# A change to a kernel

A Trainium2 kernel in Tile. Each change is traced through the code before it is run; then its result is given, and at the end why.

## The reference

~~~python
import math
import jax, jax.numpy as jnp
from jax import lax
import numpy as np
D_MODEL = 2048
BATCH = 1
SEQ = 256
DEPTH = 2
MIX_WIDTH = D_MODEL
GLA_HEADS = 8
GLA_DV = (MIX_WIDTH // 2) // GLA_HEADS
GLA_DK = GLA_DV // 2
GLA_GATE_RANK = 16
GLA_GATE_TAU = 16.0
GLA_CHUNK = 64
SB_HEADS = 8
SB_DH = (MIX_WIDTH // 2) // SB_HEADS
SB_BLOCK = 128
D_FF = 4 * D_MODEL
EPS = 1e-6
COL_SIZES = (
    GLA_HEADS * GLA_DK,
    GLA_HEADS * GLA_DK,
    GLA_HEADS * GLA_DV,
    GLA_HEADS * GLA_DV,
    GLA_GATE_RANK,
    SB_HEADS * SB_DH,
    SB_HEADS * SB_DH,
    SB_HEADS * SB_DH,
)
D_IN = sum(COL_SIZES)
COL_SPLITS = tuple(int(v) for v in np.cumsum(COL_SIZES)[:-1])
kernel_name = "hybrid_gla_stickbreaking_parallel_heads"
def rms_norm(x, g):
    xf = x.astype(jnp.float32)
    y = xf * lax.rsqrt(jnp.mean(xf * xf, axis=-1, keepdims=True) + EPS)
    return (y * g.astype(jnp.float32)).astype(x.dtype)
def split_heads(t, n_heads):
    b, s, _ = t.shape
    return t.reshape(b, s, n_heads, -1).transpose(0, 2, 1, 3)
def gla_chunked(q, k, v, log_a):
    b_, h_, t_, dk = q.shape
    dv = v.shape[-1]
    n = t_ // GLA_CHUNK
    f32 = jnp.float32
    q = q.astype(f32).reshape(b_, h_, n, GLA_CHUNK, dk) * (dk ** -0.5)
    k = k.astype(f32).reshape(b_, h_, n, GLA_CHUNK, dk)
    v = v.astype(f32).reshape(b_, h_, n, GLA_CHUNK, dv)
    g = log_a.astype(f32).reshape(b_, h_, n, GLA_CHUNK, dk)
    bcum = jnp.cumsum(g, axis=3)
    b_last = bcum[:, :, :, -1:, :]
    q_e = q * jnp.exp(bcum)
    k_e = k * jnp.exp(-bcum)
    causal = jnp.tril(jnp.ones((GLA_CHUNK, GLA_CHUNK), dtype=bool))
    scores = jnp.einsum('bhncd,bhnsd->bhncs', q_e, k_e)
    scores = jnp.where(causal, scores, 0.0)
    o_intra = jnp.einsum('bhncs,bhnse->bhnce', scores, v)
    k_dec = k * jnp.exp(b_last - bcum)
    u = jnp.einsum('bhncd,bhnce->bhnde', k_dec, v)
    decay = jnp.exp(b_last[:, :, :, 0, :])
    def step(state, inp):
        d, uu = inp
        return d[..., None] * state + uu, state
    s0 = jnp.zeros((b_, h_, dk, dv), f32)
    _, s_prev = lax.scan(step, s0, (jnp.moveaxis(decay, 2, 0), jnp.moveaxis(u, 2, 0)))
    s_prev = jnp.moveaxis(s_prev, 0, 2)
    o_inter = jnp.einsum('bhncd,bhnde->bhnce', q_e, s_prev)
    return (o_intra + o_inter).reshape(b_, h_, t_, dv)
def stick_breaking_attention(q, k, v):
    b_, h_, t_, d = q.shape
    n_blocks = t_ // SB_BLOCK
    qf = q.astype(jnp.float32)
    kf = k.astype(jnp.float32)
    vf = v.astype(jnp.float32)
    scale = 1.0 / math.sqrt(d)
    key_pos = jnp.arange(t_)
    def one_block(i):
        start = i * SB_BLOCK
        qb = lax.dynamic_slice_in_dim(qf, start, SB_BLOCK, axis=2)
        z = jnp.einsum('bhqd,bhkd->bhqk', qb, kf) * scale
        q_pos = start + jnp.arange(SB_BLOCK)
        mask = key_pos[None, :] < q_pos[:, None]
        log_beta = jax.nn.log_sigmoid(z)
        log_1m = jnp.where(mask, jax.nn.log_sigmoid(-z), 0.0)
        suffix = lax.cumsum(log_1m, axis=3, reverse=True) - log_1m
        a = jnp.where(mask, jnp.exp(log_beta + suffix), 0.0)
        return jnp.einsum('bhqk,bhkd->bhqd', a, vf)
    out = lax.map(one_block, jnp.arange(n_blocks))
    return jnp.moveaxis(out, 0, 2).reshape(b_, h_, t_, d)
def hybrid_layer(x, attn_norm, w_in, w_gate_up, b_gate, gla_out_norm,
                 sb_q_norm, sb_k_norm, sb_out_norm, w_o, mlp_norm, w_up, w_down):
    b_, s_, _ = x.shape
    h = rms_norm(x, attn_norm)
    proj = jnp.einsum('bsd,de->bse', h, w_in)
    g_q, g_k, g_v, g_gate, g_lr, s_q, s_k, s_v = jnp.split(proj, COL_SPLITS, axis=-1)
    gate_logits = jnp.einsum('bsr,re->bse', g_lr, w_gate_up) + b_gate
    log_a = jax.nn.log_sigmoid(gate_logits.astype(jnp.float32)) / GLA_GATE_TAU
    o_gla = gla_chunked(split_heads(g_q, GLA_HEADS), split_heads(g_k, GLA_HEADS),
                        split_heads(g_v, GLA_HEADS), split_heads(log_a, GLA_HEADS))
    o_gla = rms_norm(o_gla.transpose(0, 2, 1, 3), gla_out_norm).astype(x.dtype)
    o_gla = o_gla * jax.nn.silu(g_gate.reshape(b_, s_, GLA_HEADS, GLA_DV))
    o_gla = o_gla.reshape(b_, s_, GLA_HEADS * GLA_DV)
    sq = rms_norm(split_heads(s_q, SB_HEADS), sb_q_norm)
    sk = rms_norm(split_heads(s_k, SB_HEADS), sb_k_norm)
    o_sb = stick_breaking_attention(sq, sk, split_heads(s_v, SB_HEADS))
    o_sb = rms_norm(o_sb.transpose(0, 2, 1, 3), sb_out_norm).astype(x.dtype)
    o_sb = o_sb.reshape(b_, s_, SB_HEADS * SB_DH)
    mixed = jnp.concatenate([o_gla, o_sb], axis=-1)
    x = x + jnp.einsum('bse,ed->bsd', mixed, w_o)
    hm = rms_norm(x, mlp_norm)
    up = jnp.square(jax.nn.relu(jnp.einsum('bsd,df->bsf', hm, w_up)))
    return x + jnp.einsum('bsf,fd->bsd', up, w_down)
def setup_inputs(seed: int = 0) -> dict:
    key = jax.random.key(seed)
    ks = jax.random.split(key, 16)
    f32 = jnp.float32
    nrm = lambda k, shape, s: jax.random.normal(k, shape, f32) * s
    gain = lambda k, shape: 1.0 + 0.02 * jax.random.normal(k, shape, f32)
    return {
        "x": jax.random.normal(ks[0], (BATCH, SEQ, D_MODEL), f32),
        "attn_norm": gain(ks[1], (DEPTH, D_MODEL)),
        "w_in": nrm(ks[2], (DEPTH, D_MODEL, D_IN), D_MODEL ** -0.5),
        "w_gate_up": nrm(ks[3], (DEPTH, GLA_GATE_RANK, GLA_HEADS * GLA_DK), GLA_GATE_RANK ** -0.5),
        "b_gate": nrm(ks[4], (DEPTH, GLA_HEADS * GLA_DK), 0.1),
        "gla_out_norm": gain(ks[5], (DEPTH, GLA_DV)),
        "sb_q_norm": gain(ks[6], (DEPTH, SB_DH)),
        "sb_k_norm": gain(ks[7], (DEPTH, SB_DH)),
        "sb_out_norm": gain(ks[8], (DEPTH, SB_DH)),
        "w_o": nrm(ks[9], (DEPTH, MIX_WIDTH, D_MODEL), MIX_WIDTH ** -0.5),
        "mlp_norm": gain(ks[10], (DEPTH, D_MODEL)),
        "w_up": nrm(ks[11], (DEPTH, D_MODEL, D_FF), D_MODEL ** -0.5),
        "w_down": nrm(ks[12], (DEPTH, D_FF, D_MODEL), D_FF ** -0.5),
    }
def reference(x, attn_norm, w_in, w_gate_up, b_gate, gla_out_norm, sb_q_norm,
              sb_k_norm, sb_out_norm, w_o, mlp_norm, w_up, w_down):
    for l in range(DEPTH):
        x = hybrid_layer(x, attn_norm[l], w_in[l], w_gate_up[l], b_gate[l], gla_out_norm[l],
                         sb_q_norm[l], sb_k_norm[l], sb_out_norm[l], w_o[l],
                         mlp_norm[l], w_up[l], w_down[l])
    return x
_drawn_inputs = setup_inputs
def setup_inputs(seed=0):
    import zlib
    import numpy as np
    out = dict(_drawn_inputs(seed))
    spreads = {}
    factors = {'b_gate': 2.973,
     'gla_out_norm': 6.064,
     'sb_q_norm': 7.746,
     'sb_k_norm': 8.0,
     'sb_out_norm': 3.82}
    for name, (base, spread) in spreads.items():
        noise = np.random.default_rng([zlib.crc32(name.encode()), seed]).standard_normal(out[name].shape)
        drawn = base * np.exp(spread * noise) if base else spread * noise
        out[name] = __import__('jax').numpy.asarray(drawn.astype(out[name].dtype))
    for name, factor in factors.items():
        out[name] = (out[name] * factor).astype(out[name].dtype)
    return out
~~~

## The kernel

This version passes the check below. Parts that the changes do not touch are left out, as marked.

~~~python
import heapq
import math
from contextlib import ExitStack, nullcontext
import concourse.bass as bass
import concourse.tile as tile
from concourse import mybir
from concourse._compat import with_exitstack
from concourse.masks import make_identity
F32 = mybir.dt.float32
F32R = mybir.dt.float32r
BF16 = mybir.dt.bfloat16
AF = mybir.ActivationFunctionType
ALU = mybir.AluOpType
AX = mybir.AxisListType
P = 128
EPS = 1e-6
WARM0, WARM1, WARM2, WARM3 = 10, 2, 3, 1
T2 = 5
NORMS = 4
EARLY = 0.0
# ... lines 21 to 41 stand in the diff
KEPT = tuple(i for i in FASTO if i not in FASTO0)
NEAR = {(l, c): 3.5 for l in range(2) for c in (1024, 1280, 1536, 1792, 2048, 2560)}
SOON = (("k", 0),)
ACTS = 17
MM, TR, V2, V1, A2, A1 = 0.227, 0.108, 1.15, 0.61, 1.0, 0.55
LAND, ADD = 7.0, 6.0
RING, LOWS, ADDS, RAWS = 5, 4, 2, 5
NX = {"sxh": len(FASTU), "sx": max(len(FASTD), len(FASTO))}
DEPTH = 2
D = 2048
T = 256
NT = T // P
KT = D // P
DFF = 4 * D
H = 8
DK = 64
DV = 128
CHUNK = 64
RANK = 16
GATE_TAU = 16.0
NEG = -1e30
C_GQ, C_GK, C_GV, C_GG = 0, 512, 1024, 2048
C_LR = 3072
C_SQ, C_SK, C_SV = 3088, 4112, 5136
class Plan:
    GAP = 0.06
    SAME = {"DVE": 0.115, "ACT": 0.06}
    CALM = 0.5
    class Hold:
        def __init__(self, kind):
            self.kind = kind
            self.m = None
            self.left = 0
# ... lines 75 to 88 left out
    def flat(deps):
        out = []
        for d in deps:
            out.extend(Plan.flat(d) if isinstance(d, (list, tuple)) else [d])
# ... lines 93 to 100 left out
    def take(self, kind, piece):
        hold = Plan.Hold(kind)
        piece.takes.append(hold)
        return hold
    def release(self, hold, *pieces):
        for p in Plan.flat(pieces):
            p.frees.append(hold)
            hold.left += 1
    def run(self, stock):
# ... lines 110 to 136 left out
        free = dict.fromkeys(("PE", "SP", "POOL", "DVE", "ACT", "NONE"), 0.0)
        left = {p: len(p.deps) for p in self.pieces}
        at = dict.fromkeys(self.pieces, 0.0)
        ready = {"DVE": [], "ACT": [], "NONE": [], "APART": []}
        pool = {k: list(v) for k, v in stock.items()}
        order, events, count = [], [], 0
# ... lines 143 to 162 left out
        while events:
# ... lines 164 to 174 left out
            for e in free:
# ... lines 176 to 186 left out
                order.append(p)
# ... lines 188 to 207 left out
        assert len(order) == len(self.pieces)
        for p in order:
# ... lines 210 to 230 left out
):
# ... lines 232 to 241 left out
    wpool = ctx.enter_context(tc.tile_pool(name="weights", bufs=3, side="right"))
# ... lines 243 to 246 left out
    def open_scope(space, **want):
# ... lines 248 to 250 left out
        for key, bufs in want.items():
            pools[key] = es.enter_context(
                tc.tile_pool(
                    name=nm(key), bufs=bufs, reuse_waits="tile",
# ... lines 255 to 258 left out
    def act_tile(dt, shape=(P, 4, T)):
        return apool.tile(list(shape), dt, tag="act", name=nm("act"))
# ... lines 261 to 267 left out
    MLP = ("whi5", "dlo", "sxh", "sx", "ts", "raw2")
    MANUAL = {mybir.EngineType.PE, mybir.EngineType.DVE, mybir.EngineType.Activation}
    def tmp(tag, shape, dt=F32, bufs=2):
        pool = pools["att"] if tag in ATT else pools["mlp"] if tag in MLP else tpool
        return pool.tile(list(shape), dt, tag=tag, name=nm(tag), bufs=bufs)
# ... lines 273 to 288 left out
    def new_kdz():
        kdz["t"] = tmp("kdz", [P, 3, 512], bufs=1)
        nc.gpsimd.memset(kdz["t"], 0.0)
    def build_constants(holds):
        for key, shape, dt in (
            ("ident16", (P, P), BF16), ("mask16", (P, P), BF16), ("tri", (P, P), F32R),
            ("nones", (P, P), F32R), ("gmask", (P, CHUNK), F32), ("reset", (P, T), F32),
        ):
            kc[key] = tmp(key, shape, dt, bufs=1)
# ... lines 298 to 306 left out
        tri_f, nones_f = (t2_tile(hold)[:, :P] for hold in holds)
# ... lines 308 to 328 left out
        kc["lrT"] = tmp("lrT", [RANK + 1, T], bufs=1)
# ... lines 330 to 335 left out
    def load_gains(b, srcs, hold=None, queue=nc.sync):
        r = 0
        graw[b] = t2_tile(hold)[: (NA, NB)[b], :P]
        for key, src, n in srcs:
# ... lines 340 to 342 left out
            cols[key] = (b, r, n)
# ... lines 344 to 349 left out
    def gain(key, l, k=0):
        b, r0, n = cols[key]
        c = r0 + l * n + k
        return gcol[b][:, c : c + 1]
    def load_gate_up(l):
        kc["wg"] = tmp("wg", [RANK + 1, 512], bufs=1)
# ... lines 356 to 358 left out
    def load_small(hold):
        load_gains(1, (
            ("sq", sb_q_norm, 1), ("sk", sb_k_norm, 1), ("mlp", mlp_norm, KT),
            ("gla", gla_out_norm, 1), ("so", sb_out_norm, 1),
        ), hold)
    def finish_small():
        turn_gains(1)
        rq, rk = cols["sq"][1], cols["sk"][1]
# ... lines 367 to 376 left out
            c = n * 512 + i * w
            nc.sync.dma_start(xb[n][:, :, i * w : (i + 1) * w], xv[:, :, c : c + w])
    clock = [0]
    held = []
    newest = {}
    def after(n, fn):
        held.append((clock[0] + n, fn))
    def tick():
        clock[0] += 1
        due = [h for h in held if h[0] <= clock[0]]
        for h in due:
            held.remove(h)
        with ExitStack() as es:
            for ins in newest.values():
                es.enter_context(tc.issue_after(ins))
            for h in due:
                h[1]()
    def inv_rms_parts(ss, n, width, own=None):
        y, t = own or (stat(n), stat(n))
        def mean():
            nc.vector.tensor_scalar(ss, ss, 1.0 / width, EPS, ALU.mult, ALU.add)
        def root():
            nc.scalar.activation(y, ss, AF.Ln)
            nc.scalar.activation(y, y, AF.Exp, scale=-0.5)
        def step():
            nc.vector.tensor_tensor(t, y, y, ALU.mult)
            nc.vector.scalar_tensor_tensor(t, t, -0.5, ss, ALU.mult, ALU.mult)
            nc.vector.scalar_tensor_tensor(y, t, 1.5, y, ALU.add, ALU.mult)
        return y, (mean, root, step)
    class Operand:
        def __init__(self, key):
            self.key = key
            self.t = {}
# ... lines 410 to 415 stand in the diff
        def parts(self, k):
            t = self.t[k // 2]
            return t[:, k % 2, 0, :], t[:, k % 2, 1, :]
        def both(self, k):
            return self.t[k // 2][:, k % 2].rearrange("p a t -> p (a t)")
    def keeps(op, i):
        return op.key == "hT" or op.key == "mixed" and i in KEPT
# ... lines 423 to 429 stand in the diff
        todo = []
        def sums():
            a11, a21, a12, a22 = (t[:, k, r * P : (r + 1) * P] for k in range(2) for r in range(2))
            n = 4 if keep else 3
            e.append(t2_tile(hold)[:, : n * P].rearrange("p (k c) -> p k c", c=P))
            s = e[0][:, 3, :] if keep else a21
            nc.vector.tensor_tensor(s, a21, a22, ALU.subtract)
            nc.vector.tensor_tensor(e[0][:, 0, :], a11, s, ALU.subtract)
            nc.vector.tensor_tensor(
                e[0][:, 1:3, :], t.rearrange("p k (r c) -> p k r c", c=P)[:, 1],
                e[0][:, :1, :].to_broadcast([P, 2, P]), ALU.subtract,
            )
# ... lines 442 to 448 stand in the diff
                        op.fourth[i] = tmp("sx", [P, 3, 2, P], F32R, bufs=NX["sx"])[:, :1]
                    else:
                        if "t" not in op.fourth:
                            op.fourth["t"] = act_tile(F32R, (P, 4, 2, P))
                        op.fourth[i] = op.fourth["t"][:, f : f + 1]
                    todo.append((op.fourth[i], e[0][:, 3:]))
            if i not in op.t:
                todo.append((op.pair(i), t))
            for d, src in todo:
                nc.scalar.activation(d[:, :, 0, :], src, AF.Copy)
        def low():
            for d, src in todo:
                nc.vector.tensor_tensor(d[:, :, 1, :], src, f32(d[:, :, 0, :]), ALU.subtract)
        return sums, high, low
    def operand_parts(op, n, h2, key, l, place):
        i = 2 * n + h2
        got = []
        def turn():
            pt = place()
            for j in range(2):
                for tt in range(NT):
                    c = (2 * h2 + j) * P
                    nc.tensor.transpose(
                        pt[:, j * T + tt * P : j * T + (tt + 1) * P],
                        xb[n][:, tt, c : c + P], ident,
                    )
            got.extend((pt[:, j * T : (j + 1) * T], gain(key, l, 2 * i + j)) for j in range(2))
        def high():
            d = op.pair(i)
            for j, (src, g) in enumerate(got):
                his.append(
                    nc.scalar.activation(d[:, j, 0, :], src, AF.Copy, scale=g).ins
# ... lines 481 to 494 left out
    def norm_operand(op, n, key, l, between=None):
        both = [operand_parts(op, n, h2, key, l, ps_tile) for h2 in range(2)]
        got = None
        for h2, (turn, high, low, scaled) in enumerate(both):
# ... lines 499 to 504 left out
            if i in FASTR:
                k = FASTR.index(i)
                if k % 2 == 0:
                    turned0["t"] = act_tile(F32, (P, 2, 2, T))
# ... lines 509 to 523 left out
    def weight_loads(w2d, r0, c0, kt, width, fine=False, halves=1):
        raw = wpool.tile([P, kt, 2048 // kt], F32, tag="raw", name=nm("raw"))
        src = w2d[r0 : r0 + kt * P, c0 : c0 + width].rearrange("(k p) n -> p k n", p=P)
        step = 1 if fine else kt // halves
        def issue(s):
            nc.sync.dma_start(raw[:, s : s + step, :width], src[:, s : s + step, :])
        return raw, [lambda s=s: issue(s) for s in range(0, kt, step)]
    def weight_parts(w2d, r0, c0, kt, width, fine=False, halves=1, order=lambda k: None,
                     begun=None):
        full = 2048 // kt
        raw, loads = begun or weight_loads(w2d, r0, c0, kt, width, fine, halves)
        for issue in loads:
            issue()
        for s in range(2):
# ... lines 538 to 541 left out
            for q in range(0, hk, step):
                r = raw[:, s * hk + q : s * hk + q + step, :width]
                h = hi[:, q : q + step, :width]
                dep = order(s * hk + q)
# ... lines 546 to 552 left out
    def first_unit(op, w2d, c0, width, hooks, order, ahead):
        acc = [new_bank(m) for m in (5, 7)]
        for i in range(4):
            def prep(i):
                return list(weight_parts(
                    w2d, 4 * i * P, c0, 4, width, halves=2, order=lambda k: order(i, k),
# ... lines 559 to 580 left out
    hT = Operand("hT")
# ... lines 582 to 591 left out
    begun = weight_parts(
        w_in[0], 0, C_GV, 4, 512, fine=True, order=lambda k: his[max(1, k)],
# ... lines 594 to 599 left out
    parts0 = [norm_operand(hT, 0, "attn", 0, begin)]
# ... lines 601 to 603 left out
    def next_x(n):
        load_x(n)
        with tc.issue_after(st["mm"]):
            norm_operand(hT, n, "attn", 0)
# ... lines 608 to 610 left out
        after((3, 5, 6, 7)[n], lambda n=n: norm_squares(n, ssq_first))
    u0 = first_unit(
        hT, w_in[0], C_GV, 512, hooks,
        lambda i, k: his[4 * i + 3], parts0,
    )
    gv0 = act_tile(F32, (P, NT, 512))
# ... lines 617 to 620 left out
    add, aside, take, release = plan.add, plan.aside, plan.take, plan.release
# ... lines 622 to 625 left out
    count = {"load": 0, "high": 0}
# ... lines 627 to 632 left out
        before = got[-DEEP[kind]] if len(got) >= DEEP[kind] else []
# ... lines 634 to 642 left out
    def full_tile():
        return lazy(lambda: act_tile(F32, (P, NT, 512)))
    def combine(dst, a, b, op=ALU.add):
        nc.vector.tensor_tensor(dst, a, b, op)
    def vector(dst, a, b, *deps, op=ALU.add):
        return add("DVE", V1, lambda: combine(dst(), a(), b(), op), *deps)
    def squares(n, ss):
        p = add("ACT", 2 * A1, lambda: norm_squares(n, ss(), hold), x_done[n])
        hold = take("t2", p)
        release(hold, p)
        return p
    def norm_end(ss, *deps):
        box = {}
        def total():
            tot = stat(NT)
            box["rr"], box["parts"] = inv_rms_parts(tot, NT, D)
            nc.vector.tensor_reduce(tot, ss(), AX.X, ALU.add)
            box["parts"][0]()
        a = add("DVE", 0.3, total, *deps)
        b = add("ACT", 0.6, lambda: box["parts"][1](), a)
        box["done"] = add("DVE", 0.4, lambda: box["parts"][2](), b)
        return box
    class Unit:
        def __init__(self, l, kind, q=0, n2=0):
            self.l, self.kind, self.q, self.n2 = l, kind, q, n2
        def at(self, *key):
            return (self.kind, self.q, self.n2) == key
    def unit_order(u):
        for key in ((u.l, u.kind, u.q, u.n2), (u.l, u.kind, u.n2), (u.l, u.kind), (u.kind, u.n2), u.kind):
            if key in UNITS:
                return UNITS[key]
    def seeded(u):
        if u.kind not in ("o", "down"):
            return ()
        for key in ((u.l, u.kind, u.q, u.n2), (u.kind, u.q, u.n2), (u.kind, u.n2), u.kind):
# ... lines 678 to 683 stand in the diff
        return added(u, j) and j in (unit_order(u)[0][0], unit_order(u)[0][-1])
    def step_banks(u, j, is_fast):
        if added(u, j) and not by_columns(u, j):
            return ((2, 4, 3, 8),) * 2
        return ((2, 3), (5, 7), (1, 6), (4,)) if is_fast else ((2, 4), (3, 8))
    def weights(u, i):
        if u.kind == "o":
            src = w_o[u.l][2 * i * P : (2 * i + 2) * P, u.n2 * 1024 : (u.n2 + 1) * 1024]
        elif u.kind == "up":
            c0 = u.q * 2048 + u.n2 * 1024
            src = w_up[u.l][2 * i * P : (2 * i + 2) * P, c0 : c0 + 1024]
        elif u.kind in ROWS:
            c0 = {"iv": C_SV, "ik": C_SK, "qk": C_GQ, "sq": C_SQ}[u.kind]
            src = w_in[u.l + 1][2 * i * P : (2 * i + 2) * P, c0 : c0 + 1024]
        else:
            r0 = u.q * 2048 + 2 * i * P
            src = w_down[u.l][r0 : r0 + 2 * P, u.n2 * 1024 : (u.n2 + 1) * 1024]
        return src.rearrange("(k p) n -> p k n", p=P)
    def raw_tile(kind):
        if kind == "r":
            return tmp("raw2", [P, 2, 1024], bufs=2)
        return wpool.tile([P, 2, 1024], F32, tag="raw", name=nm("raw"))
    def load(u, i):
        box = []
        kind = "r" if count["load"] % RAWS >= 3 else "w"
        count["load"] += 1
        def fn():
            box.append(raw_tile(kind))
            dst, src = box[0], weights(u, i)
            if by_columns(u, i):
                for c in range(2):
                    nc.sync.dma_start(
                        dst[:, c, :].rearrange("p (k n) -> p k n", k=2),
                        src[:, :, c * 512 : (c + 1) * 512],
                    )
            else:
                nc.sync.dma_start(dst, src)
        before, readers = slot(kind)
        piece = add("SP", 2.9, fn, opened["mlp"] if kind == "r" else [], lag=LAND)
        piece.after = before
        return (lambda: box[0]), piece, readers
    def parts(src, readers, deps, n=2, by_dma=False, view=None, cols=None):
        box = {}
        kind = "p"
# ... lines 728 to 735 left out
        before, users = slot(kind)
        def high():
            box["h"] = (
                tmp("whi5", [P, 2, 512], F32R, bufs=1) if kind == "q"
# ... lines 740 to 745 left out
        def negated():
            box["l"] = tmp("dlo", [P, 2, 512], F32R, bufs=ADDS)
# ... lines 748 to 767 left out
    def steps(u, op, j, is_fast, r, ld, readers):
# ... lines 769 to 796 left out
        def first():
            box["13"] = tmp("ts", [P, 2, 512], bufs=1)
# ... lines 799 to 816 left out
        ]
    def block_of(n2, m):
        c, tt = divmod((2, 4, 3, 8).index(m), NT)
        return xb[2 * n2 + c][:, tt, :]
    def seed(n2, m):
        def fn():
            banks[m] = new_bank(m)
            nc.scalar.activation(banks[m], block_of(n2, m), AF.Copy)
        return add("ACT", A1, fn, free[m], x_done.get(2 * n2 + (m in (3, 8)), []))
    def product(m, blocks, box, begin, end, on_seed):
        if begin and not on_seed:
            banks[m] = new_bank(m)
        begin = begin and not on_seed
        for i, (a, c) in enumerate(blocks):
            ah, al = a()
            h, lo = box["h"][:, c], box["l"][:, c]
            o = banks[m]
            nc.tensor.matmul(o, ah, h, start=begin and i == 0, stop=False, skip_group_check=on_seed)
            nc.tensor.matmul(o, ah, lo, start=False, stop=False, skip_group_check=on_seed)
            nc.tensor.matmul(o, al, h, start=False, stop=end and i + 1 == len(blocks), skip_group_check=on_seed)
    def bk(m):
        return lambda: banks[m]
    def made(op, i, get, tag, first, *source):
        box, holds = [], []
        is_fast = i in sums_of(op)
        def part(k):
            if not box:
                box.extend(forms(op, i, get(), tag, holds[0] if holds else None))
            box[k]()
        e = add("DVE", 1.05, lambda: part(0), first) if is_fast else first
        b = add(
            "ACT", A1 * (2 if is_fast else 1), lambda: part(1), e,
            opened["mlp"] if is_fast and tag else [],
# ... lines 850 to 855 stand in the diff
        if is_fast:
            holds.append(take("t2", e))
        for hold in (*holds, *source):
            release(hold, low)
        return e, low
    def turned(n, h2, m, op, key, l, tag):
        turn, high, low, scaled = operand_parts(op, n, h2, key, l, lambda: new_bank(m))
        i = 2 * n + h2
        a = add("PE", 4 * TR, turn, x_done[n], free[m])
        if i in sums_of(op):
            box = []
            b = add("ACT", A1, lambda: box.append(scaled(hold=hold)), a)
            hold = take("t2", b)
            free[m] = [b]
            return made(op, i, lambda: box[0], tag, b, hold)[1]
        b = add("ACT", A1, high, a)
        op.holds["t", i] = take("act", b)
        c = add("DVE", 1.0, low, b)
        free[m] = [b, c]
        return c
    def down_tail(u):
        end = u.kind == "down" and u.q == 3 and u.l + 1 == DEPTH
        n2 = u.n2
        x11, x21, x12, x22 = (
            (lambda ap=xb[2 * n2 + c][:, tt, :]: ap) for c in range(2) for tt in range(2)
        )
        box = {}
        def dw():
            return box["w"]
        def copy():
            box["w"] = t2_tile(box["hold"])
            nc.scalar.activation(box["w"], banks[1], AF.Copy)
        def sums(p, seeds):
            if len(seeds) == 4:
# ... lines 890 to 894 left out
                box["hold"] = take("t2", w)
# ... lines 896 to 904 left out
            box["hold"] = take("t2", c)
# ... lines 906 to 910 left out
            if 3 not in seeds and 8 not in seeds:
                right = xb[2 * n2 + 1]
# ... lines 913 to 931 left out
        def store(c, tt):
            if end:
                n = 2 * n2 + c
                nc.sync.dma_start(ov[:, tt, n * 512 : (n + 1) * 512], xb[n][:, tt, :])
        def half(c, p):
            got = []
            for tt, (m, dst) in enumerate((((2, x11), (4, x21)), ((3, x12), (8, x22)))[c]):
                turn = m == 4 and "minus" in box
                before = [box["s"][2 * c + tt]] + [box["s"][3]] * turn if "minus" in box else (
                    box["s"][2 * c + tt] if end and n2 else []
                )
                def fn(m=m, dst=dst, tt=tt, turn=turn):
                    combine(dst(), banks[m], dst(), ALU.subtract if turn else ALU.add)
                    if n2:
# ... lines 946 to 948 left out
                if end and not n2:
                    add("NONE", 0.0, lambda tt=tt: store(c, tt), *got[-2:])
            x_done[2 * n2 + c] = got
        return sums, half, None
    def up_tail(u):
        box = {}
        into = u.kind not in ROWS
        norm = R[u.l]["up"] if into else R[u.l + 1]["in"]
        holds = {}
        def y(h, tt):
            return lambda: box[h][:, tt, :]
        def copy():
            box[0], box[1] = act_tile(F32, (P, NT, 512)), act_tile(F32, (P, NT, 512))
            nc.scalar.activation(box[0][:, 0, :], banks[1], AF.Copy)
        def new_dw():
            box["w"] = t2_tile(box["hold"])
            combine(box["w"], banks[6], box[0][:, 0, :], ALU.subtract)
        def sums(p, seeds):
            c = add("ACT", A1, copy, p[1])
            holds.update((h, take("act", c)) for h in range(2))
            w = add("DVE", V1, new_dw, c, p[6])
            box["hold"] = take("t2", w)
            a = vector(y(1, 0), bk(5), lambda: box["w"], w, p[5])
            b = vector(y(0, 1), bk(7), lambda: box["w"], w, p[7])
            d = vector(y(1, 1), bk(5), y(0, 1), b, p[5])
            release(box["hold"], a, b)
            free.update({1: [c], 6: [w], 5: [a, d], 7: [b]})
            box["s"] = (c, b, a, d)
        def half(h, p):
            box["r", h] = []
            for tt, m in enumerate(((2, 4), (3, 8))[h]):
                minus = ALU.subtract if (h, tt) == (0, 1) else ALU.add
                before = [box["s"][2 * h + tt]] + [box["s"][3]] * ((h, tt) == (0, 1))
                a = vector(y(h, tt), bk(m), y(h, tt), p[m], before, op=minus)
                free[m] = [a]
                def relu(tt=tt):
                    nc.scalar.activation(
                        box[h][:, tt, :], box[h][:, tt, :],
                        AF.Relu if into else AF.Copy, scale=norm["rr"][:, tt : tt + 1],
                    )
                box["r", h].append(add("ACT", A1, relu, a, norm["done"]))
            if not into:
# ... lines 991 to 996 stand in the diff
                    for j in range(2):
                        for tt in range(NT):
                            c = (2 * i + j) * P
                            nc.tensor.transpose(
                                pt[:, j * T + tt * P : j * T + (tt + 1) * P],
                                box[h][:, tt, c : c + P], ident,
                            )
                def square(i=i):
                    box["t", h, i] = t2_tile(box["hold", h, i], (P, 2, T))
                    nc.scalar.activation(
                        box["t", h, i].rearrange("p j t -> p (j t)"),
                        box["p", h, i], AF.Square,
                    )
                a = add("PE", 4 * TR, turn_one, box["r", h], free[m])
                release(holds[h], a)
                sq = add("ACT", A1, square, a, box.get("sq"))
                box["hold", h, i] = take("t2", sq)
                box["sq"] = sq
                free[m] = [sq]
                pair = 4 * u.n2 + 2 * h + i
                done["down", u.q, pair] = made(
                    op, pair, lambda i=i: box["t", h, i], "sx", sq, box["hold", h, i]
                )[1]
        return sums, half, turn
    def big_unit(u, was, tail, after_tail):
        order, quick, _ = unit_order(u)
        op = {"o": mixed, "up": hm, "down": up.get((u.l, u.q)), **dict.fromkeys(ROWS, hN)}[u.kind]
        final = u.kind in ("down", "o") and u.n2 == 1 or u.at("up", 3, 1)
        of_pair, uses = {j: 0 for j in order}, []
        for j in order:
            uses.append(step_banks(u, j, j in quick)[of_pair[j]])
# ... lines 1028 to 1034 stand in the diff
            (box, h, lo, users), prods = next(running[j])
            ready = done.get((u.kind if u.kind not in ROWS else "in", u.q, j))
            for m, blocks in prods:
                begin, end = m not in begun, last_use[m] == k
                begun.add(m)
                on_seed = m in seeded(u)
                if begin and on_seed:
                    seeds[m] = seed(u.n2, m)
                p[m] = add(
                    "PE", 3 * MM * len(blocks),
                    lambda a=(m, blocks, box, begin, end, on_seed): product(*a),
                    h, lo, ready, (seeds[m] if on_seed else free[m]) if begin else [],
                )
                for tile_users in users:
# ... lines 1049 to 1054 stand in the diff
            if k < 2 and was and was.kind == "up":
                after_tail[2](k)
            if k < 2 and was and was.kind == "o":
                n = 2 * was.n2 + k
                for h2 in range(2):
                    done["up", 0, 2 * n + h2] = turned(
                        n, h2, ((5, 7), (1, 6))[k][h2], hm, "mlp", u.l, "sxh"
                    )
            if 0 <= u.l < DEPTH - 1 and k < 2 and (u.at("down", 3, 1) or u.kind == ROWS[0]):
                n = k + 2 * (u.kind == ROWS[0])
                for h2 in range(2):
                    done["in", 0, 2 * n + h2] = turned(
                        n, h2, ((5, 7), (1, 6))[k][h2], hN, "attn", u.l + 1, "sxh"
                    )
            if k == max(last_use[m] for m in (5, 7, 1, 6)):
                tail[0](p, seeds)
            for c, ms in enumerate(((2, 4), (3, 8))):
                if k == max(last_use[m] for m in ms):
                    tail[1](c, p)
    def narrow(l, c0, w, ms):
        from_lr = w % P
        per = 8 if w == 256 else 4
        lds = []
        for i in range(KT // per):
            box = []
            def fn(i=i, box=box):
                box.append(raw_tile("w").rearrange("p a (b n) -> p (a b) n", b=per // 2))
                rows = w_in[l][per * i * P : per * (i + 1) * P]
                nc.sync.dma_start(
                    box[0][:, :, : w - from_lr],
                    rows[:, c0 : c0 + w - from_lr].rearrange("(k p) n -> p k n", p=P),
                )
                if from_lr:
# ... lines 1088 to 1110 left out
        for g, (raw, ld, readers) in enumerate(lds):
            for s in range(2):
                box, h, lo, users = parts(
                    lambda s=s, raw=raw: raw[0][:, hk * s : hk * (s + 1), :w],
                    readers, ld, view=view, cols=hk * w,
                )
                for i in range(hk):
                    k = per * g + hk * s + i
                    for tt, m in enumerate(ms):
# ... lines 1120 to 1126 left out
                        if (c0, k % 2) == (C_GG + 512, 1):
                            release(op.holds["t", k // 2], p[tt])
# ... lines 1129 to 1139 left out
    def into_bank(length, fn, *deps):
# ... lines 1141 to 1145 left out
        box["hold"] = take("bank", p)
# ... lines 1147 to 1160 left out
    def norm_tile(key, hold, n):
        tile_ = spool.tile([P, 8], F32, tag=f"{key}{hold.m}", name=nm("st"), bufs=1)
# ... lines 1163 to 1179 left out
    def heads_norm(core, rows, w, *deps):
# ... lines 1181 to 1184 left out
        for i, (row, dep) in enumerate(rows):
            hold = Plan.Hold("t2")
            sq = lazy(lambda hold=hold: t2_tile(hold))
            def square(row=row, sq=sq):
                nc.scalar.activation(sq()[:, :w], row(), AF.Square)
            def total(i=i, sq=sq):
                nc.vector.tensor_reduce(
                    ss()[:, i * nh : (i + 1) * nh],
                    sq()[:, :w].rearrange("p (h d) -> p h d", d=P), AX.X, ALU.add,
# ... lines 1194 to 1228 left out
    def scores(qT, kT, h, *deps):
# ... lines 1230 to 1246 left out
        def begin():
            z["a"], z["b"] = (new_bank(hold.m) for hold in z["holds"])
# ... lines 1249 to 1251 left out
        z["holds"] = [take("bank", first), take("bank", first)]
# ... lines 1253 to 1256 left out
        def absolute():
            a = z["ha"] = tmp("ha", [P, W], bufs=1)
# ... lines 1259 to 1268 left out
        def high():
            z["hh"] = tmp("hh", [P, W], F32R, bufs=1)
            nc.scalar.activation(z["hh"], z["ha"], AF.Copy)
        def low():
            z["hl"] = tmp("hl", [P, W], F32R, bufs=1)
# ... lines 1274 to 1285 left out
        def weigh():
            A = z["hA"] = tmp("hA", [P, W], bufs=1)
# ... lines 1288 to 1297 left out
        for hold in z["holds"]:
# ... lines 1299 to 1326 left out
    def to_operand(op, i, o, gcol, turn_in, *deps, sums=False):
# ... lines 1328 to 1346 left out
        if sums:
            b = add("ACT", 0.68, scaled, a)
            box["hold"] = take("t2", b)
            done_with(hold, b)
            done["o", 0, i] = made(op, i, lambda: box["t"], "sx", b, box["hold"])[1]
            return a
        b = add("ACT", 0.68, high, a)
        op.holds["t", i] = take("act", b)
# ... lines 1355 to 1358 left out
    def attend(l):
# ... lines 1360 to 1374 left out
        small_hold = take("t2", o) if l == 0 else None
# ... lines 1376 to 1379 left out
        spare = [take("t2", consts) for _ in range(2)]
# ... lines 1381 to 1387 left out
        holds = {}
        if l == 0:
# ... lines 1390 to 1393 left out
            def gains():
                nc.vector.tensor_copy(gcol[1], pg()[:, :NB])
                rq, rk = cols["sq"][1], cols["sk"][1]
# ... lines 1397 to 1407 left out
        def copies(dst, ms, p, c, w, hold_key, *deps):
            out, prev = [], []
            for tt, m in enumerate(ms):
# ... lines 1411 to 1414 left out
                if tt == 0 and hold_key:
                    holds[hold_key] = take("act", a)
# ... lines 1417 to 1423 left out
        qT = [lazy(lambda: act_tile(F32)) for _ in range(2)]
        kT = [lazy(lambda: act_tile(F32)) for _ in range(2)]
        turns = {}
        def turn_heads(key, nat, nat_hold, c, w, dst, h0, scale, deps, *more):
            muls = heads_norm(add if key in SOON and l == 0 else core, rows(nat, c, w, deps), w, *more)
            for i in range(0, w // P, 2):
                a, b = heads_turn(nat, c // P + i, dst, h0 + i, scale, muls, R["small"])
                if (key, "hold") not in turns:
                    turns[key, "hold"] = take("act", b)
                elif (key, "prev") in turns:
                    b.deps += turns[key, "prev"]
                turns[key, "prev"] = [b]
                turns[key, h0 + i] = b
                release(nat_hold, a)
        gq = lambda: gqk[:, l : l + 1]
        def keys_queries(g, *more):
            src, ready, hold = natural["ik", g]
            turn_heads(("k", g), src, hold, 0, 512, kT[g], 0, None, ready, *more)
            src, ready, hold = natural["sq", g]
            turn_heads(("q", g), src, hold, 0, 512, qT[g], 0, gq, ready, *more)
        def head_group(g):
            first = {}
            for hp in range(2):
                h = 2 * hp
                vsrc, vready, vhold = natural["iv", g]
# ... lines 1449 to 1451 left out
                for key in ("q", "k"):
                    release(turns[(key, g), "hold"], f)
                a, po, hold = sb_out(A, vsrc, h, e, vready)
                release(vhold, a)
                o = lazy(lambda: tmp("on", [P, 512], bufs=2))
                b, muls = normed(po, hold, o, a, was_used.get(("on", hp), []))
                was_used["on", hp] = [
                    to_operand(mixed, 4 + 2 * g + hp, o, lambda: gain("so", l), into_bank, muls)
# ... lines 1460 to 1477 left out
        def gates(b, *deps):
# ... lines 1479 to 1487 left out
            def logs():
                if b == 0:
                    got["e"] = [tmp("eg", [P, 4, T], bufs=3) for _ in range(3)]
                    got["dec"] = tmp("dec", [P, 4, 4], bufs=1)
# ... lines 1492 to 1526 left out
            box["ha"] = take("t2", c)
# ... lines 1528 to 1530 left out
            box["hc"] = take("t2", c)
# ... lines 1532 to 1549 left out
        def gla_ready(gate_done, *deps):
            src, ready, nat_hold = natural["qk", 0]
            for b in range(2):
# ... lines 1553 to 1555 left out
                def zero(b=b, box=box):
                    z = got["z", b] = act_tile(F32, (P, 2, 2, T))
# ... lines 1558 to 1566 left out
                holds["z", b] = take("act", zp)
# ... lines 1568 to 1570 left out
            src, ready, nat_hold = natural["qk", 1]
            got["ke"], got["kd"] = lazy(lambda: act_tile(F32)), lazy(lambda: tmp("kd", [P, 4, T], bufs=1))
            prev = []
            for b in range(2):
# ... lines 1575 to 1580 left out
                if b == 0:
                    holds["ke"] = take("act", c)
# ... lines 1583 to 1603 left out
        def gla_pair(e, v, vc, *deps):
# ... lines 1605 to 1630 left out
            def carry():
                S = box["S"] = tmp("S", [P, 3, P], bufs=2)
# ... lines 1633 to 1655 left out
            box["hold"] = take("t2", x)
# ... lines 1657 to 1679 left out
            release(holds["z", e // 2], a)
            release(holds["ke"], c)
            if e % 2 == 0:
                ons["t", e // 2] = lazy(lambda: act_tile(F32, (P, 2, 512)))
# ... lines 1684 to 1686 left out
            if e % 2 == 0:
                ons["hold", e // 2] = take("act", b)
# ... lines 1689 to 1691 left out
        def gate(g, y, done_of, hold):
# ... lines 1693 to 1716 left out
            for hp in range(2):
# ... lines 1718 to 1730 left out
                release(ohold, to_operand(
                    mixed, e, o, lambda: gain("gla", l), into((5, 7)[hp]), a, sums=e in FASTO
                ))
        vt = {}
        if l == 0:
            v0 = lazy(lambda: tmp("v4", [P, NT, 512], bufs=2))
# ... lines 1737 to 1749 left out
        for (kind, g), bs in zip(kinds, ms):
            p = narrow(l, c0[kind] + 512 * g, wide.get(kind, 512), bs)
            if kind == "va":
                def low_rank(tt, m):
                    if tt == 0:
                        got["lr"] = tmp("lr", [P, NT, RANK], bufs=1)
# ... lines 1756 to 1762 left out
                vn = lazy(lambda: tmp("v4", [P, NT, 512], bufs=2))
# ... lines 1764 to 1783 left out
            elif kind == "gv":
                vg = lazy(lambda: tmp("v4", [P, NT, 512], bufs=2))
# ... lines 1786 to 1791 left out
            else:
# ... lines 1793 to 1796 left out
                if g == 0:
                    close = add("NONE", 0.0, lambda: open_scope("sbuf", mlp=1), using["att"])
                    opened["mlp"] = [close]
                    for _ in range(4):
                        take("bank", close)
                gate(g, gt, gg, holds["gg", g])
    R = {l: {} for l in range(DEPTH)}
    R["small"] = []
    mixed = hm = None
    up = {}
    before = [add("PE", 12 * MM, None) for _ in range(5)]
# ... lines 1808 to 1810 left out
    for i in range(8):
        hT.holds["t", i] = kept()
    turned_holds = [kept() for _ in range((len(FASTR) + 1) // 2)]
# ... lines 1814 to 1821 left out
    hN = hT
    for k, i in enumerate(FASTR):
        e, done["in", 0, i] = made(hT, i, lambda i=i: turned0[i], "sxh", before[-2])
        release(turned_holds[k // 2], e)
    def run_units(units, was):
        after_tail = None
        for u in units:
            tail = (down_tail if u.kind in ("o", "down") else up_tail)(u)
# ... lines 1830 to 1833 left out
            if u.at("o", 0, 1):
                ss = lazy(new_ssq)
                R[u.l]["up"] = norm_end(ss, [squares(n, ss) for n in range(4)])
            if u.at("down", 3, 1) and u.l + 1 < DEPTH:
                ss = lazy(new_ssq)
                R[u.l + 1]["in"] = norm_end(ss, [squares(n, ss) for n in range(4)])
    run_units([Unit(-1, k) for k in ROWS], None)
    for l in range(DEPTH):
        mixed, hm = Operand("mixed"), Operand("hm")
# ... lines 1843 to 1846 left out
        units = [Unit(l, "o", 0, n2) for n2 in range(2)]
        units += [Unit(l, k, q, n2) for q in range(4) for k in ("up", "down") for n2 in range(2)]
        if l + 1 < DEPTH:
            hN = Operand("hT")
            units += [Unit(l, k) for k in ROWS]
# ... lines 1852 to 1885 left out
~~~

## The check

Each version is built for the chip and then run in the instruction-level simulator with its race detector on. The run must end, and the outputs must be finite and agree with the reference within bounds. A version can fail by a data race, a semaphore race, a deadlock, NaN or inf, wrong values, a read of memory that it has not written, or a refusal by the build. The simulator fills memory that was never written with NaN and refuses most reads of bytes that still belong to an earlier tile. Tile gives a tile its slot at its first write; tiles of one tag take their slots in the order in which the code first writes them, while other ready work may be reordered; a deadlock over slots is found when the kernel is built.

## Change 1, to the kernel above

~~~diff
--- before.py
+++ after.py
@@ -21,21 +21,25 @@
 ROWS = ("iv", "qk", "ik", "sq")
 BIG = ("up", "down") + ROWS
 UNITS = {
-    "up": ([0, 1, 0, 1, 3, 1, 1, 3, 2, 2, 3, 3, 4, 4, 5, 5, 5, 5, 6, 6, 6, 6, 7, 7], (1, 3, 5, 6), (2, 7)),
-    "down": ([0, 1, 0, 1, 3, 1, 1, 3, 2, 2, 3, 3, 4, 4, 5, 5, 5, 5, 6, 6, 6, 6, 7, 7], (1, 3, 5, 6), (2, 7)),
-    "iv": ([0, 0, 1, 3, 1, 2, 2, 1, 1, 3, 4, 4, 5, 5, 5, 6, 5, 6, 6, 6, 7, 7], (1, 5, 6), (2, 7)),
-    "qk": ([0, 1, 1, 1, 0, 3, 1, 3, 3, 2, 4, 2, 3, 4, 5, 4, 4, 5, 5, 5, 6, 6, 6, 6, 7, 7], (1, 3, 4, 5, 6), (2, 7)),
-    "ik": ([0, 1, 1, 1, 0, 3, 1, 3, 3, 2, 4, 2, 3, 4, 5, 4, 4, 5, 5, 5, 6, 6, 6, 6, 7, 7], (1, 3, 4, 5, 6), (2, 7)),
-    "sq": ([0, 1, 1, 1, 0, 3, 1, 3, 3, 2, 4, 2, 3, 4, 5, 4, 4, 5, 5, 5, 6, 6, 6, 6, 7, 7], (1, 3, 4, 5, 6), (2, 7)),
-    (-1, "sq"): ([0, 1, 0, 1, 3, 1, 1, 3, 2, 2, 3, 3, 4, 4, 5, 5, 5, 5, 6, 6, 6, 6, 7, 7], (1, 3, 5, 6), (2, 7)),
-    ("o", 0): ([4, 4, 5, 6, 0, 6, 0, 5, 1, 1, 7, 1, 0, 1, 0, 3, 2, 7, 2, 3], (0, 1), (5, 7)),
-    ("o", 1): ([4, 0, 4, 0, 1, 0, 1, 1, 0, 5, 1, 5, 6, 2, 6, 2, 2, 3, 3, 3, 2, 3, 7, 7], (0, 1, 2, 3), (5, 7)),
-    (1, "o", 0): ([4, 6, 4, 0, 6, 0, 0, 5, 1, 5, 1, 0, 1, 2, 1, 2, 7, 7, 3, 3], (0, 1), (5, 7)),
-    (1, "o", 1): ([4, 0, 4, 0, 1, 1, 0, 0, 1, 5, 1, 6, 2, 5, 6, 2, 3, 2, 3, 3, 2, 3, 7, 7], (0, 1, 2, 3), (5, 7)),
+    ('up', 0): ([0, 1, 0, 1, 3, 1, 3, 2, 1, 2, 3, 3, 4, 4, 5, 5, 5, 5, 6, 6, 6, 6, 7, 7], (1, 3, 5, 6), (2, 7)),
+    ('up', 1): ([0, 1, 0, 1, 3, 1, 1, 3, 2, 2, 3, 3, 4, 4, 5, 5, 5, 5, 6, 6, 6, 6, 7, 7], (1, 3, 5, 6), (2, 7)),
+    ('down', 0): ([0, 1, 0, 1, 3, 1, 1, 3, 2, 3, 2, 3, 4, 4, 5, 5, 5, 5, 6, 6, 6, 6, 7, 7], (1, 3, 5, 6), (2, 7)),
+    ('down', 1): ([0, 1, 0, 1, 3, 1, 1, 3, 2, 2, 3, 3, 4, 4, 5, 5, 5, 5, 6, 6, 6, 6, 7, 7], (1, 3, 5, 6), (2, 7)),
+    (0, 'down', 3, 1): ([0, 1, 0, 1, 3, 1, 1, 3, 2, 2, 3, 3, 4, 4, 5, 5, 5, 5, 6, 6, 6, 6, 7, 7], (1, 3, 5, 6), (2, 7)),
+    'iv': ([0, 0, 1, 3, 1, 2, 2, 1, 1, 3, 4, 4, 5, 5, 5, 6, 5, 6, 6, 6, 7, 7], (1, 5, 6), (2, 7)),
+    'qk': ([0, 1, 1, 1, 0, 3, 1, 3, 3, 2, 4, 2, 3, 4, 5, 4, 4, 5, 5, 5, 6, 6, 6, 6, 7, 7], (1, 3, 4, 5, 6), (2, 7)),
+    'ik': ([0, 1, 1, 1, 0, 3, 1, 3, 3, 2, 4, 2, 3, 4, 5, 4, 4, 5, 5, 5, 6, 6, 6, 6, 7, 7], (1, 3, 4, 5, 6), (2, 7)),
+    'sq': ([0, 1, 1, 1, 0, 3, 1, 3, 3, 2, 4, 2, 3, 4, 5, 4, 4, 5, 5, 5, 6, 6, 6, 6, 7, 7], (1, 3, 4, 5, 6), (2, 7)),
+    (-1, 'sq'): ([0, 1, 0, 1, 3, 1, 1, 3, 2, 2, 3, 3, 4, 4, 5, 5, 5, 5, 6, 6, 6, 6, 7, 7], (1, 3, 5, 6), (2, 7)),
+    ('o', 0): ([4, 4, 5, 6, 0, 6, 0, 5, 1, 1, 7, 1, 0, 1, 0, 3, 2, 7, 2, 3], (0, 1), (5, 7)),
+    ('o', 1): ([4, 0, 4, 0, 1, 0, 1, 1, 0, 5, 1, 5, 6, 2, 6, 2, 2, 3, 3, 3, 2, 3, 7, 7], (0, 1, 2, 3), (5, 7)),
+    (1, 'o', 0): ([4, 6, 4, 0, 6, 0, 0, 5, 1, 5, 1, 0, 1, 2, 1, 2, 7, 7, 3, 3], (0, 1), (5, 7)),
+    (1, 'o', 1): ([4, 0, 4, 0, 1, 1, 0, 0, 1, 5, 1, 6, 2, 5, 6, 2, 3, 2, 3, 3, 2, 3, 7, 7], (0, 1, 2, 3), (5, 7)),
 }
 SEEDED = {("o", 1): (2, 4, 3, 8), "down": (2, 4, 3, 8), (1, "down", 3, 1): ()}
-FASTU = UNITS["up"][1]
-FASTD = UNITS["down"][1]
+LOADS = (0, 1, 2, 3, 7, 5, 6, 4)
+FASTU = UNITS["up", 0][1]
+FASTD = UNITS["down", 0][1]
 FASTR = UNITS["qk"][1]
 FASTO0 = UNITS["o", 0][1]
 FASTO = UNITS["o", 1][1]
@@ -410,6 +414,7 @@
             self.x = {}
             self.fourth = {}
             self.holds = {}
+            self.late = ()
         def pair(self, i):
             self.t[i] = act_tile(F32R, (P, 2, 2, T))
             return self.t[i]
@@ -423,7 +428,7 @@
     def fourth_at(op, i):
         return (KEPT if op.key == "mixed" else FASTR).index(i)
     def sums_of(op):
-        return {"mixed": FASTO, "hT": FASTR, "hm": FASTU, "up": FASTD}[op.key]
+        return {"mixed": FASTO, "hT": FASTR, "hm": FASTU, "up": FASTD}[op.key] + op.late
     def forms(op, i, t, tag, hold):
         keep = keeps(op, i)
         e = []
@@ -442,7 +447,7 @@
         def high():
             if e:
                 f = fourth_at(op, i) if keep else 0
-                op.x[i] = tmp("sx" if f >= NX["sxh"] else tag, [P, 3, 2, P], F32R, bufs=NX["sx" if f >= NX["sxh"] else tag])
+                op.x[i] = act_tile(F32R, (P, 4, 2, P))[:, :3] if i in op.late else tmp("sx" if f >= NX["sxh"] else tag, [P, 3, 2, P], F32R, bufs=NX["sx" if f >= NX["sxh"] else tag])
                 todo.append((op.x[i], e[0][:, :3]))
                 if keep:
                     if f > 3:
@@ -678,6 +683,8 @@
             if key in SEEDED:
                 return SEEDED[key]
         return ()
+    def late(u):
+        return u.kind == "down" and tuple(i for i in unit_order(u)[1] if i not in FASTD)
     def added(u, j):
         return j in unit_order(u)[2]
     def by_columns(u, j):
@@ -850,6 +857,8 @@
         )
         if is_fast and keeps(op, i) and "fourth" not in op.holds:
             op.holds["fourth"] = take("act", b)
+        if i in op.late:
+            op.holds["late", i] = take("act", b)
         if ("t", i) not in op.holds:
             op.holds["t", i] = take("act", b)
         low = add("DVE", 1.1 if is_fast else V1, lambda: part(2), b)
@@ -991,6 +1000,7 @@
                 natural[u.kind, h] = (lambda: box[h]), box["r", h], holds[h]
         def turn(h):
             op = up.setdefault((u.l, u.q), Operand("up"))
+            op.late = late(Unit(u.l, "down", u.q, 1))
             for i, m in enumerate(((5, 7), (1, 6))[h]):
                 def turn_one(i=i, m=m):
                     pt = box["p", h, i] = new_bank(m)
@@ -1028,7 +1038,7 @@
             of_pair[j] += 1
         last_use = {m: k for k, ms in enumerate(uses) for m in ms}
         begun, p, running, seeds = set(), {}, {}, {}
-        raw = {j: load(u, j) for j in (range(8) if u.kind in BIG else dict.fromkeys(order))}
+        raw = {j: load(u, j) for j in (LOADS if late(u) else range(8) if u.kind in BIG else dict.fromkeys(order))}
         for k, j in enumerate(order):
             if j not in running:
                 running[j] = steps(u, op, j, j in quick, *raw[j])
@@ -1049,6 +1059,8 @@
                     tile_users.append(p[m])
                 if final and ("t", j) in op.holds:
                     release(op.holds["t", j], p[m])
+                if m == 6 and ("late", j) in op.holds and u.n2:
+                    release(op.holds["late", j], p[m])
                 last_row = u.kind == ROWS[-1] or u.at("o", 0, 1)
                 if last_row and j in quick and m == 5 and keeps(op, j):
                     release(op.holds["fourth"], p[m])
~~~

### Trace

**Step 1: the hunks.**
- `UNITS`: "up" and "down" are split by n2. Only the orders of `('up', 0)` and `('down', 0)` change at all. This affects when banks 1 to 8, the raw tiles, the "ts"/"dlo"/"whi5" tiles and the PE products come up.
- `LOADS` is a new order for raw loads. `FASTU` and `FASTD` are read from the new keys.
- `Operand.late = ()` is a new field, and `sums_of` appends it.
- `forms.high` takes an act tile [P,4,2,P] sliced to three when `i in op.late`.
- `def late(u)` is added. `made` gains an "act" hold, `turn` sets `op.late`, the raw dict may use `LOADS`, and a release is added at bank 6.

**Step 2: does every lookup find a key?** `unit_order` tries `(u.l, u.kind, u.q, u.n2), (u.l, u.kind, u.n2), (u.l, u.kind), (u.kind, u.n2), u.kind`. For Unit(0,"up",2,0) the first three are absent and `("up", 0)` is hit. Unit(0,"down",3,1) hits the four-part key. Unit(1,"down",3,1) falls to `('down', 1)`. The rows units have n2 0 and q 0, and still reach "iv" and the others, with (-1,"sq") reached by (l, kind). The plain keys "up" and "down" are gone, and the only printed readers of them, `FASTU` and `FASTD`, are changed too. `SEEDED` is a separate dict and keeps its "down" key.

**Step 3: what does `late` yield?** `tuple(i for i in unit_order(u)[1] if i not in FASTD)`. FASTD is (1, 3, 5, 6). The quick sets of `('down', 0)`, `('down', 1)` and `(0, 'down', 3, 1)` are all (1, 3, 5, 6). Every down unit therefore gives (), while any other kind gives False.

Could False reach `+ op.late` and raise? The only assignment is `op.late = late(Unit(u.l, "down", u.q, 1))`, whose kind is "down", so the value is the tuple (). All other Operands hold () from `__init__`. The sum is tuple plus tuple, so `sums_of` returns what it returned before.

**Step 4: the late branches.** In `forms`, `i in op.late` is false for every i, so the new `act_tile(F32R, (P, 4, 2, P))[:, :3]` is never made and the old `tmp` call is taken with the same tag and bufs. In `made`, no "late" hold is taken, so the "act" stock is not charged further. At bank 6, `("late", j) in op.holds` is false. `LOADS if late(u) else range(8) if u.kind in BIG else ...`: () and False are both falsy, so up and down still use range(8), and "o" still uses its order. `LOADS` is dead data.

**Step 5: counts in the new orders.** `step_banks` gives four entries for a quick pair, two for the others.

For ('up', 0):
- 0 at steps 0, 2.
- 1 at 1, 3, 5, 8.
- 3 at 4, 6, 10, 11.
- 2 at 7, 9.
- The rest, from step 12, is unchanged.

For ('down', 0): 1 at 1, 3, 5, 6; 3 at 4, 7, 9, 11; 2 at 8, 10. Every pair has its full count, so `of_pair` stays in range and `next(running[j])` is called as often as before.

**Step 6: banks, up 0 by hand.** k0 pair 0 → (2,4). k1 pair 1 → (2,3). k2 pair 0 → (3,8). k3 pair 1 → (5,7). k4 pair 3 → (2,3). k5 pair 1 → (1,6). k6 pair 3 → (5,7). k7 pair 2 is added. `by_columns` asks for the first or the last pair of the order, 0 or 7, so pair 2 takes (2,4,3,8). k8 pair 1 → (4).

Is any bank begun by a different product, or left without a start? Bank 2 begins at k0, 4 at k0, 3 at k1, 8 at k2, 5 and 7 at k3, 1 and 6 at k5. These are the same openers as in the old order. In down 0, steps 0 to 7 are identical to the old order, so the seeds at `begin and on_seed` are attached to the same products too. The PE accumulates in program order: the Trainium skill's page "TensorE: Matmul & The Clock Gate" states that MATMULs start and complete in program order, so k7 then k8 onto bank 4 is a plain accumulation. The sum is reordered in fp32 only. `ready` in `Plan.run` has heaps for DVE, ACT, NONE and APART and none for PE. The dispatch lines themselves are left out.

**Step 7: last uses and tails.** All last uses come from steps 12 to 23, where the lists agree with the old ones: (5,7) and (1,6) end in pair 6's steps 19 and 20, banks 2, 4, 3, 8 at 23. `tail[0]` and `tail[1]` fire at the old k. `after_tail[2](k)` and `turned` run at k 0 and 1, and their banks 5, 7, 1, 6 are opened by the unit only at k3 and k5, so `free[m]` still refers to the transposes' readers.

**Step 8: are operands made before use?** Pairs 4 to 7 of "up" or "down" are registered at k 0 and 1, and first read at k12. Pairs 0 to 3 come from the previous unit. `done.get` finds them; the moved steps 6 to 10 use pairs 1, 2 and 3 only.

**Step 9: raw slots.** Loads run 0 to 7, three "w" then two "r" per five. Load 5 (used at 14) replaces raw 0, last used at step 2. Load 6 (step 15 or later) replaces raw 1, now live up to step 8 in up 0. Load 7 (step 22) replaces raw 2, live to 9 or, in down 0, to 10. The next unit's load 0 replaces raw 3, done by 11. Each release precedes the need, so no slot cycle forms on SP.

**Step 10: can the closer interleaving of quick pairs lock "ts", which has one buffer, or "dlo", which has two?** In up 0, pair 3's second step (6) now precedes pair 1's fourth (8). The bodies of `steps` and `slot` are partly left out, so this cannot be closed from them alone. What is printed: `("o", 1)`, unchanged, has pair 0 at 1, 3, 5, 8 and pair 1 at 4, 6, 7, 10. The later pair's second and third steps both precede the earlier one's fourth, a deeper overlap through the same `steps` function. The split of pair 2 (7, 9 and 8, 10) around a quick step is found in "qk" as 2 at 9, 11 with pair 3 between nothing but pair 4 at 10. This supports, without proving, that the allocator follows step order.

**Step 11: holds.** `final` releases `op.holds["t", j]` once per product, and the product totals per pair are equal to the old. `take` counts for "t2", "bank" and "act" do not change. SBUF size is untouched, since no new tile is ever made.

**Step 12: weighing.** No fault follows from the printed lines. All late machinery is inert, and the live change is a permutation of six steps in two orders. The riskiest new access is pair 3's second step before pair 1's last one. No printed line of `steps` closes it fully; the order of `("o", 1)` carries a deeper form of it. The remaining risk is a slot deadlock in unseen lines. The forecast is a pass.

Verdict before the run: it passes the check (chance of passing: 91 in 100).

### Result

The version passed the check.

## Why change 1 passed

A near version gave wrong values:

~~~text
output 0 (1, 256, 2048): relative error 1.015e-01 (under 2e-2 is asked for); farthest at (0, 175, 547): -0.43691447377204895 for 6.674892902374268
~~~

From that version to this one:

~~~diff
--- before.py
+++ after.py
@@ -22,18 +22,18 @@
 BIG = ("up", "down") + ROWS
 UNITS = {
-    ("up", 0): ([0, 1, 0, 1, 3, 1, 1, 3, 2, 2, 3, 3, 4, 4, 5, 5, 5, 5, 6, 6, 6, 6, 7, 7], (1, 3, 5, 6), (2, 7)),
-    ("up", 1): ([0, 1, 0, 1, 3, 1, 1, 3, 2, 2, 3, 3, 4, 4, 5, 5, 5, 5, 6, 6, 6, 6, 7, 7], (1, 3, 5, 6), (2, 7)),
-    ("down", 0): ([0, 1, 0, 1, 3, 1, 1, 3, 2, 2, 3, 3, 4, 4, 5, 5, 5, 5, 6, 6, 6, 6, 7, 7], (1, 3, 5, 6), (2, 7)),
-    ("down", 1): ([1, 0, 0, 1, 3, 1, 1, 3, 2, 7, 2, 3, 7, 5, 3, 5, 7, 5, 5, 7, 6, 6, 6, 4, 6, 4], (1, 3, 5, 6, 7), (2, 4)),
-    (0, "down", 3, 1): ([0, 1, 0, 1, 3, 1, 1, 3, 2, 2, 3, 3, 4, 4, 5, 5, 5, 5, 6, 6, 6, 6, 7, 7], (1, 3, 5, 6), (2, 7)),
-    "iv": ([0, 0, 1, 3, 1, 2, 2, 1, 1, 3, 4, 4, 5, 5, 5, 6, 5, 6, 6, 6, 7, 7], (1, 5, 6), (2, 7)),
-    "qk": ([0, 1, 1, 1, 0, 3, 1, 3, 3, 2, 4, 2, 3, 4, 5, 4, 4, 5, 5, 5, 6, 6, 6, 6, 7, 7], (1, 3, 4, 5, 6), (2, 7)),
-    "ik": ([0, 1, 1, 1, 0, 3, 1, 3, 3, 2, 4, 2, 3, 4, 5, 4, 4, 5, 5, 5, 6, 6, 6, 6, 7, 7], (1, 3, 4, 5, 6), (2, 7)),
-    "sq": ([0, 1, 1, 1, 0, 3, 1, 3, 3, 2, 4, 2, 3, 4, 5, 4, 4, 5, 5, 5, 6, 6, 6, 6, 7, 7], (1, 3, 4, 5, 6), (2, 7)),
-    (-1, "sq"): ([0, 1, 0, 1, 3, 1, 1, 3, 2, 2, 3, 3, 4, 4, 5, 5, 5, 5, 6, 6, 6, 6, 7, 7], (1, 3, 5, 6), (2, 7)),
-    ("o", 0): ([4, 4, 5, 6, 0, 6, 0, 5, 1, 1, 7, 1, 0, 1, 0, 3, 2, 7, 2, 3], (0, 1), (5, 7)),
-    ("o", 1): ([4, 0, 4, 0, 1, 0, 1, 1, 0, 5, 1, 5, 6, 2, 6, 2, 2, 3, 3, 3, 2, 3, 7, 7], (0, 1, 2, 3), (5, 7)),
-    (1, "o", 0): ([4, 6, 4, 0, 6, 0, 0, 5, 1, 5, 1, 0, 1, 2, 1, 2, 7, 7, 3, 3], (0, 1), (5, 7)),
-    (1, "o", 1): ([4, 0, 4, 0, 1, 1, 0, 0, 1, 5, 1, 6, 2, 5, 6, 2, 3, 2, 3, 3, 2, 3, 7, 7], (0, 1, 2, 3), (5, 7)),
+    ('up', 0): ([0, 1, 0, 1, 3, 1, 3, 2, 1, 2, 3, 3, 4, 4, 5, 5, 5, 5, 6, 6, 6, 6, 7, 7], (1, 3, 5, 6), (2, 7)),
+    ('up', 1): ([0, 1, 0, 1, 3, 1, 1, 3, 2, 2, 3, 3, 4, 4, 5, 5, 5, 5, 6, 6, 6, 6, 7, 7], (1, 3, 5, 6), (2, 7)),
+    ('down', 0): ([0, 1, 0, 1, 3, 1, 1, 3, 2, 3, 2, 3, 4, 4, 5, 5, 5, 5, 6, 6, 6, 6, 7, 7], (1, 3, 5, 6), (2, 7)),
+    ('down', 1): ([0, 1, 0, 1, 3, 1, 1, 3, 2, 2, 3, 3, 4, 4, 5, 5, 5, 5, 6, 6, 6, 6, 7, 7], (1, 3, 5, 6), (2, 7)),
+    (0, 'down', 3, 1): ([0, 1, 0, 1, 3, 1, 1, 3, 2, 2, 3, 3, 4, 4, 5, 5, 5, 5, 6, 6, 6, 6, 7, 7], (1, 3, 5, 6), (2, 7)),
+    'iv': ([0, 0, 1, 3, 1, 2, 2, 1, 1, 3, 4, 4, 5, 5, 5, 6, 5, 6, 6, 6, 7, 7], (1, 5, 6), (2, 7)),
+    'qk': ([0, 1, 1, 1, 0, 3, 1, 3, 3, 2, 4, 2, 3, 4, 5, 4, 4, 5, 5, 5, 6, 6, 6, 6, 7, 7], (1, 3, 4, 5, 6), (2, 7)),
+    'ik': ([0, 1, 1, 1, 0, 3, 1, 3, 3, 2, 4, 2, 3, 4, 5, 4, 4, 5, 5, 5, 6, 6, 6, 6, 7, 7], (1, 3, 4, 5, 6), (2, 7)),
+    'sq': ([0, 1, 1, 1, 0, 3, 1, 3, 3, 2, 4, 2, 3, 4, 5, 4, 4, 5, 5, 5, 6, 6, 6, 6, 7, 7], (1, 3, 4, 5, 6), (2, 7)),
+    (-1, 'sq'): ([0, 1, 0, 1, 3, 1, 1, 3, 2, 2, 3, 3, 4, 4, 5, 5, 5, 5, 6, 6, 6, 6, 7, 7], (1, 3, 5, 6), (2, 7)),
+    ('o', 0): ([4, 4, 5, 6, 0, 6, 0, 5, 1, 1, 7, 1, 0, 1, 0, 3, 2, 7, 2, 3], (0, 1), (5, 7)),
+    ('o', 1): ([4, 0, 4, 0, 1, 0, 1, 1, 0, 5, 1, 5, 6, 2, 6, 2, 2, 3, 3, 3, 2, 3, 7, 7], (0, 1, 2, 3), (5, 7)),
+    (1, 'o', 0): ([4, 6, 4, 0, 6, 0, 0, 5, 1, 5, 1, 0, 1, 2, 1, 2, 7, 7, 3, 3], (0, 1), (5, 7)),
+    (1, 'o', 1): ([4, 0, 4, 0, 1, 1, 0, 0, 1, 5, 1, 6, 2, 5, 6, 2, 3, 2, 3, 3, 2, 3, 7, 7], (0, 1, 2, 3), (5, 7)),
 }
 SEEDED = {("o", 1): (2, 4, 3, 8), "down": (2, 4, 3, 8), (1, "down", 3, 1): ()}
~~~

The place that could break is `forms`. An up pair is not kept, so `s = e[0][:, 3, :] if keep else a21` makes the first subtract write a21 - a22 over a21 in `t`; `todo.append((op.pair(i), t))` then turns that altered tile into `op.t[i]`. Such a pair serves only units that list it as quick. The code's rule: one "up" operand feeds both down halves, so both must take the same pairs as sums, unless `keeps` covers the difference. `keeps` names only "hT" and "mixed".

Here `('down', 0)`, `('down', 1)` and `(0, 'down', 3, 1)` all have (1, 3, 5, 6). `late` returns (), and `sums_of` stays FASTD.

The near version's `("down", 1)` listed 7 as quick, so `late` gave (7,) and pair 7 went through the in-place subtract, while its `("down", 0)` still took 7 as an ordinary added pair with the overwritten block. a21 is `t[:, 0, P : 2 * P]`, tokens 128 to 255; the farthest error is at token 175, column 547, inside the n2 = 0 half. That fits, though the message names no instruction. No other printed difference explains a finite error: the remaining near lines differ in quotes or reorder `('up', 0)` and `('down', 0)`.

On a chip. No chip run of this version is shown, and a pass in the simulator leaves that open.

The trace in hindsight. The forecast was right. Step 3 decided it: all three quick sets are (1, 3, 5, 6), so every late branch is dead. The trace did not ask what a nonempty `late` would do to `op.t`.

Step 7 is false: "banks 2, 4, 3, 8 at 23". Pair 7 is added and last, so `by_columns` holds and its steps are (2, 4) at 22 and (3, 8) at 23. Step 12 is false: "a permutation of six steps in two orders"; five positions differ, 6, 7, 8 in up 0 and 9, 10 in down 0.

Steps 9 and 10 rested on left-out lines of `slot` and `steps`. The pass settles the open "ts" doubt for this build.

To carry over. When one operand feeds two units whose lists of sum-form pairs may differ, check whether forming the sums overwrites the source that the plain unit also reads, and whether `keeps` covers each pair in the difference.
